# A change to a kernel

A Trainium2 kernel in Tile. Each change is traced through the code before it is run; then its result is given, and at the end why.

## The inputs

From the reference program:

~~~python
D_MODEL = 2048
BATCH = 1
SEQ = 512
DEPTH = 1
MLA_HEADS = 16
QK_NOPE_DIM = 128
QK_ROPE_DIM = 64
V_HEAD_DIM = 128
Q_LORA_RANK = 768
KV_LORA_RANK = 512
ROPE_THETA = 10000.0
Q_BLOCK = 128
MLA_WIDTH = MLA_HEADS * V_HEAD_DIM
SGU_GROUPS = 16
SGU_CHUNK = 128
SGU_WIDTH = D_MODEL
SGU_GROUP_DIM = SGU_WIDTH // SGU_GROUPS
NORM_EPS = 1e-6
IN_SPLITS = (Q_LORA_RANK, KV_LORA_RANK, QK_ROPE_DIM, MLA_WIDTH,
             SGU_WIDTH, SGU_WIDTH, SGU_WIDTH, D_MODEL, D_MODEL)
IN_WIDTH = sum(IN_SPLITS)
kernel_name = "hybrid_mla_sgu_gated_block"
_drawn_inputs = setup_inputs
def setup_inputs(seed: int = 0) -> dict:
    key = jax.random.key(seed)
    ks = jax.random.split(key, 16)
    L, D = DEPTH, D_MODEL
    f32 = jnp.float32
    def nrm(k, shape, fan_in, mult=1.0):
        return jax.random.normal(k, shape, f32) * (mult * fan_in ** -0.5)
    def gain(k, shape):
        return 1.0 + 0.01 * jax.random.normal(k, shape, f32)
    x = jax.random.normal(ks[0], (BATCH, SEQ, D), f32)
    c = jax.random.normal(ks[1], (BATCH, D), f32)
    positions = jnp.broadcast_to(jnp.arange(SEQ, dtype=jnp.int32)[None], (BATCH, SEQ))
    return {
        "x": x,
        "c": c,
        "positions": positions,
        "attn_norm_g": gain(ks[2], (L, D)),
        "w_ada": nrm(ks[3], (L, D, 3 * D), D, 0.1),
        "b_ada": 0.01 * jax.random.normal(ks[4], (L, 3 * D), f32),
        "w_in": nrm(ks[5], (L, D, IN_WIDTH), D),
        "q_norm_g": gain(ks[6], (L, Q_LORA_RANK)),
        "w_uq": nrm(ks[7], (L, Q_LORA_RANK, MLA_HEADS * (QK_NOPE_DIM + QK_ROPE_DIM)), Q_LORA_RANK),
        "kv_norm_g": gain(ks[8], (L, KV_LORA_RANK)),
        "w_ukv": nrm(ks[9], (L, KV_LORA_RANK, MLA_HEADS * (QK_NOPE_DIM + V_HEAD_DIM)), KV_LORA_RANK),
        "sgu_norm_g": gain(ks[10], (L, SGU_WIDTH)),
        "w_spatial": nrm(ks[11], (L, SGU_GROUPS, SGU_CHUNK, SGU_CHUNK), SGU_CHUNK),
        "b_spatial": 1.0 + 0.02 * jax.random.normal(ks[12], (L, SGU_GROUPS, SGU_CHUNK), f32),
        "w_out": nrm(ks[13], (L, D, D), D),
        "final_norm_g": gain(ks[14], (D,)),
    }
def setup_inputs(seed=0):
    import zlib
    import numpy as np
    out = dict(_drawn_inputs(seed))
    spreads = {}
    factors = {'attn_norm_g': 8.0,
     'b_ada': 8.0,
     'q_norm_g': 8.0,
     'w_uq': 8.0,
     'kv_norm_g': 8.0,
     'w_ukv': 8.0,
     'sgu_norm_g': 8.0,
     'w_spatial': 3.948,
     'b_spatial': 8.0,
     'final_norm_g': 5.574}
    for name, (base, spread) in spreads.items():
        noise = np.random.default_rng([zlib.crc32(name.encode()), seed]).standard_normal(out[name].shape)
        drawn = base * np.exp(spread * noise) if base else spread * noise
        out[name] = __import__('jax').numpy.asarray(drawn.astype(out[name].dtype))
    for name, factor in factors.items():
        out[name] = (out[name] * factor).astype(out[name].dtype)
    return out
~~~

## The kernel

This version passes the check below. Parts that the changes do not touch are left out, as marked.

~~~python
import math
from contextlib import ExitStack
import numpy as np
import concourse.bass as bass
import concourse.tile as tile
from concourse import mybir
from concourse.masks import make_identity
from concourse._compat import with_exitstack
F32 = mybir.dt.float32
F32R = mybir.dt.float32r
BF16 = mybir.dt.bfloat16
I32 = mybir.dt.int32
AF = mybir.ActivationFunctionType
ALU = mybir.AluOpType
AX = mybir.AxisListType
PSUM = bass.MemoryType.PSUM
P = 128
D = 2048
S = 512
KC = D // P
NB = S // P
H = 16
EPS = 1e-6
SCALE = 1.0 / math.sqrt(192.0)
NEG = -1.0e30
GW = 1024
# ... lines 27 to 47 left out
class Stream:
# ... lines 49 to 51 left out
        self.his, self.los = ([(pool, tag + e, pad, None) for pool, tag in parts] for e, pad in zip("hl", PAD))
        self.next_raw = self.next_hi = self.next_lo = 0
        self.limit = None
        self.src, self.raw, self.hi, self.hl, self.early = [], {}, {}, {}, set()
        self.n_dma = self.n_cast = self.n_low = 0
        self.before = {}
        self.held, self.look = 0, len(raws)
    def add(self, ap, n, to=None, off=SAME, fetch=None, after=-1, fine=False):
        self.src.append((ap, n, to, off, fetch, after, fine))
        return len(self.src) - 1
    def dma_to(self, i):
        i = min(i, len(self.src) - 1 if self.limit is None else self.limit)
        while self.n_dma <= i:
            k = self.n_dma
            ap, n, _, _, fetch, after, fine = self.src[k]
# ... lines 67 to 71 left out
            if ap is not None:
# ... lines 73 to 75 left out
                if isinstance(tags, str):
                    tile_ = pool.tile([P, GW], F32, tag=tags, name=f"{tags}_{k}")
# ... lines 78 to 86 left out
            self.raw[k] = fetch(t) if fetch else t
            self.n_dma += 1
    def more_raws(self, raws):
        self.raws = self.raws[self.next_raw:] + self.raws[:self.next_raw] + raws
        self.next_raw = len(self.raws) - len(raws)
    def tile(self, k, e, which, turn):
# ... lines 93 to 96 left out
        return pool.tile([P, GW + pad], F32R, tag=tag, name=f"{tag}_{k}")[:, o:o + GW]
    def pieces(self, k):
        n, fine = self.src[k][1], self.src[k][6]
        sls = [slice(0, n // 2), slice(n // 2, n)] if fine else [slice(0, n)]
        raw = self.raw[k]
        return [(sl, raw[0][:, sl] if len(raw) == 1 else raw[e]) for e, sl in enumerate(sls)]
    def cast_to(self, i):
        i = min(i, len(self.src) - 1)
        while self.n_cast <= i:
            k = self.n_cast
            self.dma_to(k)
            to = self.src[k][2]
            if to is not None:
                self.hi[k] = to()
            else:
# ... lines 112 to 119 stand in the diff
            k = self.n_low
            self.cast_to(k)
            hi, lo = self.hi.pop(k)
# ... lines 123 to 130 stand in the diff
            self.hl[k] = (hi, lo)
    def get(self, i, ahead=1, cast=None):
        self.split_to(i + ahead)
        if cast is not None:
            self.cast_to(cast)
        self.dma_to(self.n_low - 1 + self.look)
        return self.hl.pop(i)
@with_exitstack
def trunk_layer(ctx, tc, xT, xn, c, vecs, pos, wada, w1, w2, wv, wv3, wv4, wh, wh15, wq, wqr, wk, wvv, wo, wsT, bsp, gfin, out,
                dbg=None):
    nc = tc.nc
    ACT, DVE, PE, DMA = nc.scalar, nc.vector, nc.tensor, nc.sync
    LEFT, RIGHT = "left", "right"
    def tt(out, in0, in1, op):
        DVE.tensor_tensor(out=out, in0=in0, in1=in1, op=op)
    def stt(out, in0, scalar, in1, op0, op1, **kw):
        DVE.scalar_tensor_tensor(out=out, in0=in0, scalar=scalar, in1=in1, op0=op0, op1=op1, **kw)
    def ts(out, in0, s1, s2, op0, op1=None):
        if op1 is None:
            DVE.tensor_scalar(out=out, in0=in0, scalar1=s1, scalar2=None, op0=op0)
        else:
            DVE.tensor_scalar(out=out, in0=in0, scalar1=s1, scalar2=s2, op0=op0, op1=op1)
    def mm3(ps, ah, al, bh, bl, start, stop):
        PE.matmul(ps, ah, bh, start=start, stop=False)
        PE.matmul(ps, ah, bl, start=False, stop=False)
        PE.matmul(ps, al, bh, start=False, stop=stop)
    def hilo(hi, lo, src):
        ACT.copy(hi, src)
        tt(lo, src, hi.bitcast(F32), ALU.subtract)
    def pool(name, side=LEFT, **kw):
        return tc.tile_pool(name=name, bufs=1, side=side, reuse_waits="tile", **kw)
# ... lines 162 to 168 left out
    def nt(p, shape, dt, tag, **kw):
        uid[0] += 1
        return p.tile(shape, dt, tag=tag, name=f"{tag}_{uid[0]}", **kw)
    def bcast(src, n):
        return bass.AP(tensor=src.tensor, offset=src.offset, ap=[[0, P], [1, n]])
# ... lines 174 to 179 left out
    ws = Stream(nc, [(wp, f"wraw{i}") for i in range(3)], [(wp, f"w{i}") for i in range(2)])
# ... lines 181 to 189 left out
    DVE.tensor_copy(ones, one.broadcast_to([P, P]))
    eps = nt(cst, [P, 1], F32, "eps")
    nc.gpsimd.memset(eps, EPS)
# ... lines 193 to 198 left out
    dot0 = nt(cst, [P, 4], F32, "dot0")
    bias = nt(cst, [P, 13], F32, "bias")
    rx = nt(latp.p, [P, S], F32, "rx")
    ssv = nt(cst, [P, NB, 5], F32, "ssv")
    rv = nt(cst, [P, NB], F32, "rv")
    cosT = nt(latp.p, [P, S], F32, "cosT")
    sinT = nt(latp.p, [P, S], F32, "sinT")
    dram = ctx.enter_context(tc.tile_pool(name="dram", bufs=1, space=bass.MemoryType.DRAM))
    def scratch(name, shape):
        return dram.tile(shape, F32, name=name, tag=name)
    gate_row = scratch("gate_row", [KC, P])
    c_row = scratch("c_row", [1, D])
    v_d = scratch("v_d", [NB, P, D])
    kr_d = scratch("kr_d", [NB, P, 64])
    lat_d = [scratch(f"lat_d{i}", [P, S]) for i in range(13)]
# ... lines 214 to 219 stand in the diff
        PE.matmul(ps, ones, hi, start=True, stop=False)
        PE.matmul(ps, ones, lo, start=False, stop=True)
        return ps
    def rstd_from(out, ssq, n):
        ACT.activation(out, ssq, AF.Sqrt, bias=eps, scale=1.0 / n)
        DVE.reciprocal(out=out, in_=out)
    g1 = [ws.add(w1[k], GW) for k in range(KC)]
# ... lines 227 to 230 left out
    def onto(t, src):
        nc.gpsimd.dma_start(t, src, accum_op=ALU.add)
    def both(t, src):
        w = t[0].shape[-1]
        for e, half in enumerate(t):
            onto(half, src[:, e * w:(e + 1) * w])
        return t
    def chain_load(i, c, n):
        chain[i] = t = nt(c1[0].p, [P, GW], F32, f"raw{4 + i}")
# ... lines 240 to 264 left out
    gq, gr, gk, gvv = {}, {}, {}, {}
# ... lines 266 to 268 left out
    def add_raw(i):
        g, n = gv[steps.index(("b", "6", i))], 2 * VW["b"]
        ws.dma_to(g)
        for c, t in zip(cut([chain[i]], n), cut(ws.raw[g], n)):
            tt(c, c, t, ALU.add)
        ws.raw[g] = [chain[i][:, :n]]
        ws.early.add(g)
        ws.held -= 1
    def add_22(c, i):
        g3, g7, n = gv[steps.index((c, "3", i))], gv[steps.index((c, "7", i))], 2 * VW[c]
        ws.dma_to(g3)
        for t, u in zip(cut(ws.raw[g3], n), cut(ws.raw[g7], n)):
            tt(t, t, u, ALU.add)
    ws.limit = gv[-1]
    gr[0] = ws.add(wqr[0], 768)
    gq[0] = ws.add(wq[0], 768)
    gk[0] = ws.add(wk[0], 512)
    gvv[0] = ws.add(wvv[0], 1024, off=VALUES)
    for h in range(1, H):
        gq[h] = ws.add(wq[h], 768)
        if h % 2 == 1 and h + 1 < H:
            gr[(h + 1) // 2] = ws.add(wqr[(h + 1) // 2], 768)
        gk[h] = ws.add(wk[h], 512)
# ... lines 292 to 316 stand in the diff
        r = ws.get(i, ahead, cast)
        fs, pend[:] = pend[:run], pend[run:]
        for f in fs:
            f()
        return r
    hp = Scope("hT", side=RIGHT)
    ada = Scope("ada", side=RIGHT)
# ... lines 324 to 326 left out
    ring, n_bank = list(range(8)), [0]
    def bank_at(k):
        return nt(psp.p, [P, S], F32, f"ps{k}")
    def bank():
        n_bank[0] += 1
        return bank_at(ring[(n_bank[0] - 1) % len(ring)])
    cact = nt(ada.p, [P, D], F32, "cact")
    quarters = [slice(q * S, (q + 1) * S) for q in range(4)]
    halves = (slice(0, D // 2), slice(D // 2, D))
    crow = nt(ada.p, [CR, 4, D // CR], F32, "wada", bufs=4)
    csplit = nt(ada.p, [P, 2, D // CR], F32R, "wada", bufs=4)
    pick = nt(ada.p, [P, CR, P], F32R, "wada", bufs=4)
    DVE.tensor_copy(csplit, zeros.unsqueeze(2).broadcast_to([P, 2, D // CR]))
    DMA.dma_start(crow[:, 0], c.rearrange("a (r n) -> (a r) n", r=CR))
    DVE.tensor_copy(pick, ident[:, 0:CR].unsqueeze(2).broadcast_to([P, CR, P]))
# ... lines 342 to 348 left out
        for sl in (halves if j == KC else (slice(0, D),)):
# ... lines 350 to 360 left out
    def load_before(granule, f, *a):
        ws.before.setdefault(granule, []).append(lambda: f(*a))
# ... lines 363 to 384 left out
        for _ in range(n):
# ... lines 386 to 389 left out
    for q in range(4):
        for r in range(per):
            sl = slice(r * (S // per), (r + 1) * (S // per))
            for e in range(2):
                PE.matmul(cps[q][:, sl], pick[:, q * per + r], csplit[:, e], start=e == 0, stop=e == 1)
    for q, sl in enumerate(quarters):
# ... lines 396 to 402 left out
    for j in range(KC):
# ... lines 404 to 407 left out
        if j > 1:
            wH, wL = get(g1[j], ahead=0)
# ... lines 410 to 415 left out
        if j < 2:
            wH, wL = get(g1[j], ahead=0)
# ... lines 418 to 420 left out
        cols = [slice(m * P, (m + 1) * P) for m in range(8)]
# ... lines 422 to 436 left out
    def fix_to(n, between=None):
# ... lines 438 to 448 left out
        cols = slice(js[0], n_fix)
# ... lines 450 to 469 left out
    PE.matmul(pr, ones.bitcast(F32), ssx, start=True, stop=True)
    ACT.activation(rx, pr, AF.Sqrt, bias=eps, scale=1.0 / D)
    ps2 = [bank() for _ in range(5)]
    for j in range(KC):
        wH, wL = get(g2[j])
        for m in range(5):
            sl = slice(m * P, (m + 1) * P)
# ... lines 477 to 482 left out
        pend.append(lambda m=m: ACT.copy(lat[8 + m], ps2[m]))
    sums, early = {}, {}
    left, right = slice(0, S // 2), slice(S // 2, S)
# ... lines 486 to 494 left out
    def split_41(j):
        tags = [(c1[0].p, f"e{2 * j + e}") if j < 4 else (xp.p, f"x{2 * j + e}") for e in range(2)]
        hi, lo = pair_41[j] = [nt(pl, [P, S], F32R, tag) for pl, tag in tags]
# ... lines 498 to 507 left out
        for dst, src in leaving:
# ... lines 509 to 513 left out
    def keep(p, tag, ps, w=S, bufs=1):
        t = nt(p, [P, S], F32, tag, bufs=bufs)
        ACT.copy(t[:, :w], ps)
        return t
# ... lines 518 to 523 left out
    def evac_v(n):
        w, c0 = D - V0["v"], V0["v"]
        pl, tag, bufs = (xq.p, "sq", 2) if n < 2 else (latp.p, ("cosT", "sinT")[n % 2], 1)
# ... lines 527 to 535 left out
    def square_of_v(c, n, which):
        t, junk = kept_v.pop((c + which, n))
        row, col = n + 2 * (which[0] == "2"), int(which[1]) - 1
        ACT.activation(junk, t[:, :VW[c]], AF.Square, accum_out=ssv[:, row, (1 if c == "a" else 3) + col:(2 if c == "a" else 4) + col])
    WHERE = {"b1": ("cosT", "sinT"), "a6": ("lat8", "lat3"), "a2": ("lat12", "lat0"), "ay": ("cosT", "sinT"), "b6": ("lat8", "lat9"), "b2": ("lat10", "lat0"),
             "b3": ("lat3", "lat12")}
    def keep_v(c, p, n):
        pl, tag, bufs = (latp.p, WHERE[c + p][n], 1) if c + p in WHERE else (xq.p, "sq", 2)
# ... lines 544 to 577 left out
        key = c + ("y" if p in "124" else p)
# ... lines 579 to 644 left out
        return get(gv[t_], ahead=int(t_ < n_steps - 1), cast=gv[min(t_ + 2, n_steps - 1)], **kw)
# ... lines 646 to 651 left out
        wH, wL = get_step(t_, run=2 if t_ == 0 else 1)
# ... lines 653 to 672 left out
        DVE.tensor_reduce(out=rv, in_=ssv, axis=AX.X, op=ALU.add)
# ... lines 674 to 715 left out
    parts = [(wp, "w0"), (c1[0].p, "w2"), (wp, "w1")]
# ... lines 717 to 721 left out
        eng = dict(accum_op=ALU.add) if add else {}
# ... lines 723 to 734 left out
    def add(k, q, r):
        tt(raws[k, q], raws[k, q], raws[k, r], ALU.add)
    def split(s, cast):
        p, k = order[s]
        src = raws[k, {1: 11, 6: 11, 2: 11, 4: 11, 3: 12, 7: 22, 5: 21}[p]]
        pl, tag = parts[s % 3]
        off, pad = (GATES, PAD) if pl is wp else ((16, 0), (48, 16))
        hi, lo = (nt(pl, [P, GW + n], F32R, tag + e)[:, o:o + GW] for e, n, o in zip("hl", pad, off))
        split_of[s] = hi, lo
        if cast:
            ACT.copy(hi, src)
        return hi, lo, src
# ... lines 747 to 781 left out
    for k, pair in enumerate(PAIRS):
# ... lines 783 to 791 left out
        for s, (ty, _) in ((max(at_[4], w_slot(k) - 1), pair[0]), (max(at_[3], at_[7]), pair[1])):
# ... lines 793 to 836 left out
        ps = bank_for(p, k)[:, :256]
# ... lines 838 to 846 left out
            def c11():
                t = res[k, "a"][:, left]
                tt(t, ps, t, ALU.add)
# ... lines 850 to 874 left out
        DMA.dma_start(br, bass.AP(tensor=bsp.tensor, offset=bsp.offset + p * 2 * P, ap=[[0, P], [P, 2], [1, P]]))
# ... lines 876 to 928 left out
        q, ks, src = shares[i]
# ... lines 930 to 935 left out
        q, ks, _ = shares[i]
        raw, w = share_raw.pop(i), S // len(ks)
# ... lines 938 to 953 left out
        DVE.tensor_reduce(out=bias[:, m0:m0 + n], in_=turned.pop(m0)[:, :n * P].rearrange("p (n w) -> p n w", n=n),
                          axis=AX.X, op=ALU.add)
# ... lines 956 to 982 left out
        def frac(src, k, first=False):
# ... lines 984 to 1032 left out
    for i, (q, ks, _) in enumerate(shares):
# ... lines 1034 to 1058 left out
        pl = bank()
        PE.matmul(pl, ones.bitcast(F32), ss[0], start=True, stop=True)
# ... lines 1061 to 1063 left out
        DVE.reciprocal(out=o, in_=o)
# ... lines 1065 to 1075 left out
        ACT.activation(s_, t, AF.Sigmoid, bias=b_)
# ... lines 1077 to 1152 left out
    def gate_load(n, p, tile):
        q, j = divmod(n, KC)
        if ("c", q) not in gp:
            gp["c", q] = nt(p, [P, S], F32, "cq")
            DMA.dma_start(gp["c", q], bass.AP(tensor=c_row.tensor, offset=c_row.offset + q * S, ap=[[0, P], [1, S]]))
        gp[n] = tile()
        DMA.dma_start(gp[n], wada[2 * KC + j][:, q * S:(q + 1) * S])
# ... lines 1160 to 1182 left out
    def to_attention():
# ... lines 1184 to 1187 left out
        bp = Scope("B")
        tp = bp.p
# ... lines 1190 to 1192 left out
    last = slot_of[n_pairs - 1]
# ... lines 1194 to 1197 left out
        ws.limit = gr[0] + n
# ... lines 1199 to 1205 left out
    bp = tp = None
    for s in range(-4, 0):
        done[0] = s
        wH, wL = get_step(n_steps + s, run=0)
# ... lines 1210 to 1217 left out
    ws.raws, ws.look = [(wp, f"wraw{i}") for i in range(3)], 3
    ws.next_raw = 2
    ws.his, ws.next_hi, ws.next_lo = [(wp, f"w{i}h", PAD[0], None) for i in range(2)], 1, 1
# ... lines 1221 to 1240 left out
    for s, (p, k) in enumerate(order):
# ... lines 1242 to 1246 left out
        ps, rt_, (wH, wL) = bank_for(p, k), rights[p], split_of.pop(s)
        cols = [slice(c * P, (c + 1) * P) for c in range(8)]
        first = p in (1, 5, 6)
        for c in range(8):
            xh, xl = rt_(c)
# ... lines 1252 to 1257 left out
    ws.limit = None
# ... lines 1259 to 1261 left out
    assert not [1 for e in events.values() if any(e.values())]
    for i in (8, 9):
        lat_split(i)
    place, kept = {}, {}
# ... lines 1266 to 1271 left out
    def at(name, dt, shape=(P, S)):
        if isinstance(place[name], str):
            return nt(latp.p, list(shape), dt, place[name])
        i, e = place[name]
        if i not in kept:
            kept[i] = parts_tiles(i)
        t = kept[i][e]
        return t if dt is F32R else t.bitcast(F32)
    krh, krl = at("krh", F32R), at("krl", F32R)
    hilo(krh, krl, kr[0])
    ring[:], n_bank[0] = [3, 4, 5, 6, 7, 1, 2], 0
    c1[0].close()
    ga = Scope("G")
    g2p = Scope("G2")
# ... lines 1286 to 1305 stand in the diff
        if meanwhile:
            meanwhile()
        ps = bank()
        for k in range(6):
            sl = slice(k * P, (k + 1) * P)
            mm3(ps, wH[:, sl], wL[:, sl], lh[k], ll[k], k == 0, k == 5)
        qh, ql = at("qh", F32R), at("ql", F32R)
        q0 = nt(full.p, [P, P], F32, "q0")
        ACT.copy(q0, ps[:, :P])
        hilo(qh[:, P:], ql[:, P:], ps[:, P:])
        qt[h] = (qh, ql, q0)
    def rproj(p):
        wH, wL = get(gr[p])
        ps = bank_at(0)
        for k in range(6):
            sl = slice(k * P, (k + 1) * P)
            mm3(ps, wH[:, sl], wL[:, sl], lh[k], ll[k], k == 0, k == 5)
        return ps
    def rfinish(p, src, m2):
# ... lines 1325 to 1327 left out
        lo_, hi_ = slice(0, 64), slice(64, 128)
        ACT.copy(a[lo_], r[lo_])
        ACT.copy(b[hi_], r[hi_])
        tt(a[hi_], r[lo_], a[lo_].bitcast(F32), ALU.subtract)
        tt(b[lo_], r[hi_], b[hi_].bitcast(F32), ALU.subtract)
        qs[2 * p], qs[2 * p + 1] = a, b
    def kproj(h):
        wH, wL = get(gk[h])
        ps = bank()
        for k in range(4):
            sl = slice(k * P, (k + 1) * P)
# ... lines 1339 to 1346 left out
    def vproj(p):
        wH, wL = get(gvv[p])
        pss = []
        for t2 in range(2):
            ps = bank().rearrange("p (n w) -> p n w", n=2)
            for n in range(2):
                tk = slice((2 * t2 + n) * P, (2 * t2 + n + 1) * P)
                for k in range(4):
                    sl = slice(k * 256, (k + 1) * 256)
                    mm3(ps[:, n], lh[6 + k][:, tk], ll[6 + k][:, tk], wH[:, sl], wL[:, sl], k == 0, k == 3)
            pss.append(ps)
        def finish():
# ... lines 1359 to 1369 left out
    def scores(h):
# ... lines 1371 to 1374 left out
        dst = {3: s3, 2: s2[:, :384], 1: s1[:, :256], 0: s1[:, 256:384]}
# ... lines 1376 to 1386 left out
    def softmax(dst, between=None):
# ... lines 1388 to 1410 left out
    def transposes(pr_, js):
        w = sum((NB - j) * P for j in js)
        ps = bank()[:, :w]
# ... lines 1414 to 1420 left out
        parts = {}
        o = 0
        for j in js:
            n = (NB - j) * P
            parts[j] = (th[:, o:o + n], tl[:, o:o + n])
            o += n
        def finish():
            n = w - P * (NB - 1 in js)
            if n < w:
                parts[NB - 1] = nt(full.p, [P, P], F32, "p3")
                ACT.copy(parts[NB - 1], ps[:, n:])
            hilo(th[:, :n], tl[:, :n], ps[:, :n])
            return parts
        return finish
    mh, ml = [None] * H, [None] * H
    def pv(h, parts):
        ps = bank()
        hc = slice((h % 2) * P, (h % 2 + 1) * P)
        for j in range(NB):
            if j < NB - 1:
                vh, vl = vv[h // 2][j // 2]
                mm3(ps[:, j * P:], vh[:, j % 2, hc], vl[:, j % 2, hc], parts[j][0], parts[j][1], j == 0, False)
# ... lines 1443 to 1463 stand in the diff
    gp.clear()
    def gate_dots(h):
        for n in pieces[h] if h < len(pieces) else ():
            gate_dot(n)
# ... lines 1468 to 1474 stand in the diff
        row = nt(tp, [P, S], F32, "sig", bufs=3)[:KC, :P]
        DVE.tensor_copy(row, pg[:KC, :P])
        DMA.dma_start(gate_row, row)
    merging = []
    for h in range(2):
        fetch(h)
    rps = rproj(0)
    m2 = at("m2", F32)
    swapped(m2, rps)
    qproj(0)
    ps = kproj(0)
    kfinish(0, ps)
# ... lines 1487 to 1527 stand in the diff
            gate_to_row()
        if not odd and 2 * pair < H:
            m2 = at("m2", F32)
            swapped(m2, rps)
        if more and odd:
# ... lines 1533 to 1746 stand in the diff
    ga.close()
    bp.close()
def kernel(**inputs):
    import concourse.bacc as _bacc
    from concourse.bass_utils import run_bass_kernel_spmd as _run
    arrays = layouts(inputs)
    nc = _bacc.Bacc("TRN2", target_bir_lowering=False, num_devices=1)
    aps = {n: nc.dram_tensor(f"in_{n}", a.shape, mybir.dt.from_np(a.dtype), kind="ExternalInput").ap()
           for n, a in arrays.items()}
    aps["out"] = nc.dram_tensor("out_0", (NB, P, D), F32, kind="ExternalOutput").ap()
    with tile.TileContext(nc) as tc:
        trunk_layer(tc, **aps)
    r = _run(nc, [{f"in_{n}": a for n, a in arrays.items()}], core_ids=[0])
    return r.results[0]["out_0"].reshape(1, S, D)
def layouts(inputs):
    A = {k: np.asarray(v) for k, v in inputs.items()}
# ... lines 1763 to 1767 left out
    put("xn", x.reshape(NB, P, D))
# ... lines 1769 to 1788 left out
    put("wo", colgroups(A["w_out"][0], 4))
# ... lines 1790 to 1802 left out
~~~

## The check

Each version is built for the chip and then run in the instruction-level simulator with its race detector on. The run must end, and the outputs must be finite and agree with the reference within bounds. A version can fail by a data race, a semaphore race, a deadlock, NaN or inf, wrong values, a read of memory that it has not written, or a refusal by the build. The simulator fills memory that was never written with NaN and refuses most reads of bytes that still belong to an earlier tile. Tile gives a tile its slot at its first write; tiles of one tag take their slots in the order in which the code first writes them, while other ready work may be reordered; a deadlock over slots is found when the kernel is built. The race detector takes semaphore waits and drains, with what follows from them, as order. Queue order serves between TensorE's matmuls and transposes, except in the row-tile case below; on another engine it does not order a compute instruction's write after an earlier compute instruction's read, whatever the distance. It also counts as data races, when nothing orders them, two engines on one PSUM bank and 32-partition quadrant, reads included; two matmuls from different row tiles of one tiling mode into one bank and quadrant; and two Pool instructions in which different Q7 cores both read or both write the same 16 partitions, the cores being counted from each operand's start partition. A wait on an engine's compute instruction covers its earlier compute instructions. Most reads of SBUF or PSUM bytes last written under another tensor's name are refused, padding included.

## Change 1, to the kernel above

~~~diff
--- before.py
+++ after.py
@@ -112,8 +112,9 @@
                 self.hi[k] = self.tile(k, 0, self.his, self.next_hi), None
                 self.next_hi = (self.next_hi + 1) % len(self.his)
             self.n_cast += 1
-            for sl, src in self.pieces(k):
-                self.nc.scalar.copy(self.hi[k][0][:, sl], src)
+            for e, (sl, src) in enumerate(self.pieces(k)):
+                hi = self.hi[k][0]
+                self.nc.scalar.copy(hi[e] if isinstance(hi, list) else hi[:, sl], src)
     def split_to(self, i):
         i = min(i, len(self.src) - 1)
         while self.n_low <= i:
@@ -123,8 +124,9 @@
             if lo is None:
                 lo = self.tile(k, 1, self.los, self.next_lo)
                 self.next_lo = (self.next_lo + 1) % len(self.los)
-            for sl, src in self.pieces(k):
-                self.nc.vector.tensor_tensor(out=lo[:, sl], in0=src, in1=hi[:, sl].bitcast(F32), op=ALU.subtract)
+            for e, (sl, src) in enumerate(self.pieces(k)):
+                h, l = (hi[e], lo[e]) if isinstance(hi, list) else (hi[:, sl], lo[:, sl])
+                self.nc.vector.tensor_tensor(out=l, in0=src, in1=h.bitcast(F32), op=ALU.subtract)
             self.n_low += 1
             self.held -= self.src[k][0] is not None and k not in self.early
             del self.raw[k]
@@ -214,6 +216,7 @@
     rope_d = scratch("rope_d", [3, P, P])
     latn_d = [scratch(f"latn_d{i}", [P, S]) for i in range(10)]
     out_d = {t: [scratch(f"{t}_d{i}", [8, P, S]) for i in range(2)] for t in "gt"}
+    token_d = {t: [scratch(f"tok{t}_{j}", [P, S]) for j in range(8)] for t in "VU"}
     lat = [nt(latp.p, [P, S], F32, f"lat{i}") for i in range(13)]
     def row_sum(hi, lo):
         ps = bank()
@@ -292,25 +295,33 @@
         if h % 2 == 0:
             gvv[h // 2] = ws.add(wvv[h // 2], 1024, off=VALUES)
     dp = [None]
+    spare = {}
     def last_tiles(i):
-        return [nt(dp[0].p, [P, GW], F32R, f"V{2 * i + e}") for e in range(2)]
-    sums_d = {p: [scratch(f"sum{p}_{i}", [P, GW + 16])[:, :GW] for i in range(4)] for p in "6324"}
+        return [[nt(spare[e], [P, S], F32R, f"{'bg'[e]}{2 * i + k}") for k in range(2)] for e in range(2)]
+    sums_d = {(c, p): [scratch(f"sum{c}{p}_{i}", [P, GW + 16])[:, :GW] for i in range(4)] for c in "ab" for p in "6324"}
     def weight_sums():
-        rounds = [[] for _ in range(24)]
-        for i in range(4):
-            d = {p: t[i] for p, t in sums_d.items()}
-            first, last, low, under = wo[0, i], wo[1, 4 + i], wo[0, 4 + i], wo[1, i]
-            for n, dst, src, add in ((0, "6", first, False), (0, "3", under, False), (1, "6", under, True), (1, "3", last, True),
-                                     (3, "2", d["3"], False), (4, "2", first, True), (6, "4", d["2"], False), (7, "4", low, True)):
-                rounds[5 * i + n].append((d[dst], src, add))
+        rounds = [[] for _ in range(H)]
+        for m in range(8):
+            cs, i = "ab"[m % 2], m // 2
+            d = {p: sums_d[cs, p][i] for p in "6324"}
+            left_, right_ = (wo[2 * (m % 2) + e] for e in range(2))
+            r = 3 * m // 2
+            for n, dst, src, add in ((0, "6", left_[i], False), (0, "3", right_[i], False),
+                                     (1, "6", right_[i], True), (1, "3", right_[4 + i], True), (1, "2", left_[i], False),
+                                     (2, "2", d["3"], True), (2, "4", left_[4 + i], False), (3, "4", d["2"], True)):
+                rounds[r + n].append((d[dst], src, add))
         return rounds
-    go = {(cg, i): ws.add(wo[cg, i], GW) for cg in (2, 3) for i in range(8)}
-    for p in "1672345":
-        for i in range(2 if p == "5" else 0, 4):
-            if p in "157":
-                go[p, i] = ws.add(wo[int(p == "7"), i + 4 * (p != "1")], GW, to=(lambda i=i: last_tiles(i)) if p == "5" else None)
-            else:
-                go[p, i] = ws.add(sums_d[p][i], GW)
+    go = {}
+    blocks = [(p[0], p[1], i) for p in "1a 1b 5a 6a 6b 2a 2b 3a 3b 4a 4b 7a 7b".split() for i in range(4)]
+    LAST_AT = (35, 39, 43, 47)
+    for s, (p, cs, i) in enumerate(blocks):
+        if p in "157":
+            go[p, cs, i] = ws.add(wo[2 * (cs == "b") + (p == "7"), i + 4 * (p != "1")], GW)
+        else:
+            go[p, cs, i] = ws.add(sums_d[cs, p][i], GW)
+        if s in LAST_AT:
+            i = LAST_AT.index(s)
+            go["5", "b", i] = ws.add(wo[2, 4 + i], GW, to=lambda i=i: last_tiles(i), fine=True)
     seq = list(go.values())
     pend = []
     def get(i, ahead=1, run=1, cast=None):
@@ -1286,20 +1297,14 @@
     full = Scope("full")
     gt, vt = [None] * H, [None] * H
     def fetch(h):
-        vt[h] = nt(bp.p, [P, S], F32, f"b{h}")
-        DMA.dma_start(vt[h], out_d["t"][h // 8][h % 8])
+        if h == H - 1:
+            vt[h] = nt(bp.p, [P, S], F32, f"b{h}")
+            DMA.dma_start(vt[h], out_d["t"][h // 8][h % 8])
         gt[h] = nt((ga if h < 8 else g2p).p, [P, S], F32, f"g{h}")
         DMA.dma_start(gt[h], out_d["g"][h // 8][h % 8])
     for h in range(2, H):
         load_before(gk[h], fetch, h)
     rounds = weight_sums()
-    def sums_round(h):
-        nc.gpsimd.tensor_copy(dot0[:, 0:1], gt[h][:, 0:1])
-        for n in (2 * h, 2 * h + 1):
-            for dst, src, add in rounds[n] if n < len(rounds) else ():
-                nc.gpsimd.dma_start(dst, src, accum_op=ALU.add if add else ALU.bypass)
-    for h in range(H - 4):
-        load_before(gk[h + 2], sums_round, h)
     qt, kt, vv, qs = {}, {}, {}, {}
     def qproj(h, meanwhile=None):
         wH, wL = get(gq[h])
@@ -1443,21 +1448,38 @@
             else:
                 PE.matmul(ps[:, j * P:], vv[h // 2][2][:, hc], parts[j], start=False, stop=True)
         return ps
+    late = []
+    def token_sums(j, v):
+        u = nt(tp, [P, S], F32, "sig", bufs=3)
+        tt(u, mh[j].bitcast(F32), ml[j].bitcast(F32), ALU.add)
+        tt(v[:, right], u[:, right], v[:, right], ALU.subtract)
+        tt(u[:, right], u[:, left], u[:, right], ALU.subtract)
+        tt(u[:, left], v[:, right], u[:, left], ALU.subtract)
+        tt(v[:, left], u[:, left], v[:, left], ALU.add)
+        nc.gpsimd.dma_start(token_d["V"][j], v)
+        nc.gpsimd.dma_start(token_d["U"][j], u)
     def merge_a(h, ps):
         m = nt(tp, [P, S], F32, "sig", bufs=3)
         tt(m, ps, gt[h], ALU.mult)
+        if h < H - 1:
+            onto(m, out_d["t"][h // 8][h % 8])
+        else:
+            tt(m, m, vt[h], ALU.add)
+        for dst, src, add in rounds[h]:
+            nc.gpsimd.dma_start(dst, src, accum_op=ALU.add if add else ALU.bypass)
         def finish():
-            tt(m, m, vt[h], ALU.add)
             mh[h] = nt(bp.p, [P, S], F32R, f"b{h}")
             ml[h] = nt((ga if h < 8 else g2p).p, [P, S], F32R, f"g{h}")
             hilo(mh[h], ml[h], m)
-        merging.append(finish)
+            if h >= 8:
+                token_sums(h - 8, m)
+        late.append(finish)
     def merge(n=None):
         fs, merging[:] = merging[:n], merging[n:] if n else []
         for f in fs:
             f()
     pieces, n = [], 2 * KC
-    for w in (3, 2, 3, 2, 3, 3) * 2:
+    for w in (4,) * 8:
         pieces.append(range(n, n + w))
         n += w
     assert n == 4 * KC
@@ -1468,7 +1490,7 @@
         gate_loads(h + 1)
     def gate_loads(h):
         for i, n in enumerate(pieces[h] if h < len(pieces) else ()):
-            gate_load(n, full.p, lambda: nt(full.p, [P, S], F32, f"ga{i}"))
+            gate_load(n, full.p, lambda: nt(bp.p, [P, S], F32, f"b{12 + i}"))
     def gate_to_row():
         pg = bank_at(0)
         PE.transpose(pg[:KC, :P], gate, ident)
@@ -1487,41 +1509,68 @@
     rfinish(0, rps, m2)
     vproj(0)
     gate_loads(0)
-    pso = None
-    def out_granule(cg, i, banks, **kw):
-        wH, wL = get(go[cg, i], **kw)
+    pbank = {}
+    def out_right(p, c):
+        if p in "67":
+            pair, tk = (V[c][:, 0], V[c][:, 1]), right if p == "6" else left
+        elif p in "23":
+            pair, tk = U[c], left if p == "2" else right
+        else:
+            c += 0 if p == "1" else 8
+            pair, tk = (mh[c], ml[c]), right if p == "4" else left
+        return [t[:, tk] for t in pair]
+    def out_block(p, i, n, w, ps, o=0, m=S):
         for k in range(2):
-            j = 2 * i + k
-            sl = slice(k * 512, (k + 1) * 512)
-            for n in range(NB):
-                tk = slice(n * P, (n + 1) * P)
-                mm3(banks[n], mh[j][:, tk], ml[j][:, tk], wH[:, sl], wL[:, sl], j == 0, j == H - 1)
+            c = 2 * i + k
+            xh, xl = out_right(p, c)
+            wh_, wl_ = (t[k] if isinstance(t, list) else t[:, k * S:(k + 1) * S] for t in w)
+            tk = slice(n * P, (n + 1) * P)
+            for e, (x_, w_) in enumerate(((xh, wh_), (xh, wl_), (xl, wh_))):
+                PE.matmul(ps[:, o:o + m], x_[:, tk], w_[:, o:o + m], start=c == 0 and e == 0 and p in "165", stop=c == 7 and e == 2,
+                          skip_group_check=True)
+    OPENS = {("1", "a"): (0, 1), ("1", "b"): (2, 3), ("5", "a"): (6, 7), ("6", "a"): (4, 5), ("6", "b"): (6, 7)}
+    def bank_key(p, c):
+        return c + ("z" if p in "67" else "w" if p == "5" else "y")
+    def run_granule(s):
+        p, c, i = blocks[s]
+        g = go[p, c, i]
+        w = get(g, cast=min(g + 2, len(ws.src) - 1) if s >= 6 else None)
+        key = bank_key(p, c)
+        if i == 0 and (p, c) in OPENS:
+            pbank[key] = [bank_at(k) for k in OPENS[p, c]]
+        for n in range(2):
+            out_block(p, i, n, w, pbank[key][n])
+    seq_first = go["1", "a", 0]
+    def finish_late():
+        for f in late:
+            f()
+        late.clear()
     for h in range(H):
         if h == H - 1:
             ring[:], n_bank[0] = [4, 5, 6, 7], 0
         dst = scores(h)
         more, odd = h + 1 < H, h % 2 == 1
         pair = h // 2 + 1
-        first = go[2, 0] if not more else gr[pair] if not odd and 2 * pair < H else None
+        first = seq_first if not more else gr[pair] if not odd and 2 * pair < H else None
         pr_ = softmax(dst, (lambda: ws.split_to(first)) if first is not None else None)
         if more:
-            qproj(h + 1, lambda: merge(1 if h == H - 2 else None))
+            qproj(h + 1, merge)
             if not odd and 2 * pair < H:
                 rps = rproj(pair)
                 gate_dots(h)
         else:
-            pso = [bank_at(k) for k in range(NB)]
-            for i in range(2):
-                out_granule(2, i, pso)
+            for s in range(4):
+                run_granule(s)
         parts_ = {}
         for js in ((0,), (1,), (2, 3)):
             parts_.update(transposes(pr_, js)())
         if more:
             kps = kproj(h + 1)
             kfinish(h + 1, kps)
-        else:
-            merge()
-            out_granule(2, 2, pso)
+        finish_late()
+        if not more:
+            for s in range(4, 6):
+                run_granule(s)
         ops = pv(h, parts_)
         merge_a(h, ops)
         if h == H - 2:
@@ -1533,214 +1582,182 @@
             rfinish(pair, rps, m2)
             vproj(pair)
             gate_dots(h)
-    merge()
+    finish_late()
+    assert not merging
     full.close()
     hp.close()
     latp.close()
+    spare.update({0: bp.p, 1: ga.p})
     dp[0] = Scope("out", side=RIGHT)
     dpp = dp[0].p
     ssy = nt(dpp, [P, NB, 5], F32, "ssy")
     ry = nt(dpp, [P, 12], F32, "ry")
     nt(dpp, [P, GW], F32R, "w2h")
-    for i in range(2):
-        nt(dpp, [P, S], F32, f"k{i}")
+    ktile = [nt(dpp, [P, S], F32, f"k{i}") for i in range(4)]
+    V = [nt(dpp, [P, 2, S], F32R, f"V{j}") for j in range(8)]
     grow = nt(dpp, [P, D], F32, "gbc")
     gfb = nt(dpp, [P, D], F32, "gfb")
-    yp = nt(dpp, [P, NB, GW], F32, "yp")
-    ys = [None] * NB
-    load_before(go[2, 7], lambda: (DMA.dma_start(grow, bcast(gate_row, D)), DMA.dma_start(gfb, bcast(gfin, D))))
-    for n in range(NB):
-        load_before(go[3, n], lambda n: DMA.dma_start(yp[:, n], xn[n][:, GW:]), n)
-    for i in range(4):
+    ys = [[nt(dpp, [P, GW], F32, f"y{c}{n}") for n in range(NB)] for c in "ab"]
+    for i in range(3):
         nt(dpp, [P, GW], F32, f"ch{i}")
-    ws.more_raws([(dpp, f"ch{i}") for i in range(4)])
-    ws.look = 7
-    U, ub, V = {}, {}, {}
-    def out_sums(j):
-        if j % 2 == 0:
-            U[j // 2] = nt(dpp, [P, 2, S], F32, f"ys{j // 2}")
-        u, v = U[j // 2][:, j % 2], nt(tp, [P, S], F32, "sig", bufs=3)
-        tt(u, mh[j].bitcast(F32), ml[j].bitcast(F32), ALU.add)
-        tt(v, mh[j + 8].bitcast(F32), ml[j + 8].bitcast(F32), ALU.add)
-        tt(v[:, right], u[:, right], v[:, right], ALU.subtract)
-        tt(u[:, right], u[:, left], u[:, right], ALU.subtract)
-        tt(u[:, left], v[:, right], u[:, left], ALU.subtract)
-        tt(v[:, left], u[:, left], v[:, left], ALU.add)
-        V[j] = nt(dpp, [P, 2, S], F32R, f"V{j}")
-        hilo(V[j][:, 0], V[j][:, 1], v)
-    def split_u(j):
-        ub[j] = nt(bp.p, [P, S], F32R, f"b{j}"), nt(ga.p, [P, S], F32R, f"g{j}")
-        hilo(*ub[j], U[j // 2][:, j % 2])
-    def out_right(p, c):
-        if p in "67":
-            pair, tk = (V[c][:, 0], V[c][:, 1]), right if p == "6" else left
-        elif p in "23":
-            pair, tk = ub[c], left if p == "2" else right
-        else:
-            c += 0 if p == "1" else 8
-            pair, tk = (mh[c], ml[c]), right if p == "4" else left
-        return [t[:, tk] for t in pair]
-    def out_block(p, i, n, w, ps, o=0, m=S):
-        for k in range(2):
-            c = 2 * i + k
-            xh, xl = out_right(p, c)
-            sl = slice(k * S + o, k * S + o + m)
-            tk = slice(n * P, (n + 1) * P)
-            for e, (x_, w_) in enumerate(((xh, w[0]), (xh, w[1]), (xl, w[0]))):
-                PE.matmul(ps[:, o:o + m], x_[:, tk], w_[:, sl], start=c == 0 and e == 0 and p in "165", stop=c == 7 and e == 2,
-                          skip_group_check=True)
-    pbank = {}
-    held = {}
-    def hold(name, n, ps, pl, tag):
-        held[name, n] = t = nt(pl, [P, S], F32, tag, bufs=3 if tag == "sig" else 1)
-        ACT.copy(t, ps)
-    def add_row(y, cols, t, out_):
-        tt(out_, t, grow[:, cols], ALU.mult)
-        tt(y, out_, y, ALU.add)
-    def square(junk, y, n, part):
-        ACT.activation(junk, y, AF.Square, accum_out=ssy[:, n, part:part + 1])
+    U = [None] * 8
+    def place_y(n, q):
+        return ys[q // 2][n][:, q % 2 * S:(q % 2 + 1) * S]
     def sig_():
         return nt(tp, [P, S], F32, "sig", bufs=3)
-    def plain_row(n, cg):
-        ps, y = pso[cg - 2][n], yp[:, n, (cg - 2) * S:(cg - 1) * S]
-        add_row(y, quarters[cg], ps, sig_())
-        if cg == 2:
-            square(ps, y, n, 0)
-        else:
-            at_out((17, 18, 29, 30)[n], square, ps, y, n, 1)
-    def weigh(t, cols, eng=None):
-        (eng or DVE).tensor_tensor(out=t, in0=t, in1=gfb[:, cols], op=ALU.mult)
-    def c11(n):
-        add_row(ys[n][:, :S], quarters[0], pbank["y"][n], sig_())
-    def difference(n, a, b):
-        tt(b, a, b, ALU.subtract)
-    def corner_row(n, name, junk):
-        t, y = held.pop(name), ys[n][:, S:]
-        add_row(y, quarters[1], t, t)
-        at_out((34, 35, 39, 38)[n], square, junk, y, n, 2)
-    def c21(n):
-        ps, y = pbank["y"][n - 2], ys[n][:, :S]
-        add_row(y, quarters[0], ps, sig_())
-        square(ps, y, n, 3)
-    def row_load(n):
-        ys[n] = nt(dpp, [P, GW], F32, f"ys{n}")
-        DMA.dma_start(ys[n], xn[n][:, :GW])
-    def early_load(i):
-        early[i] = nt(dpp, [P, GW], F32, f"ys{2 + i}")
-        DMA.dma_start(early[i], wo[0, 4 + i])
-    def early_split(i):
-        raw, (hi, lo) = early[i], last_tiles(i)
-        hilo(hi, lo, raw)
-        early[i] = hi, lo
-    def row_sum_of(n):
-        r = ry[:, n:n + 1]
-        DVE.tensor_reduce(out=r, in_=ssy[:, n, 0:4], axis=AX.X, op=ALU.add)
-        ACT.activation(r, r, AF.Sqrt, bias=eps, scale=1.0 / D)
-    todo, early = {}, [None, None]
+    todo = {}
     def at_out(s, f, *a):
         todo.setdefault(s, []).append(lambda: f(*a))
+    def token_load(t, j):
+        if t == "U":
+            U[j] = nt(bp.p, [P, S], F32R, f"b{j}"), nt(ga.p, [P, S], F32R, f"g{j}")
+        raw = U[j][1] if t == "U" else V[j][:, 1]
+        DMA.dma_start(raw.bitcast(F32), token_d[t][j])
+    def token_split(t, j):
+        hi, lo = U[j] if t == "U" else (V[j][:, 0], V[j][:, 1])
+        hilo(hi, lo, lo.bitcast(F32))
+    def row_load(c, n):
+        DMA.dma_start(ys[c][n], xn[n][:, c * GW:(c + 1) * GW])
+    def add_row(n, q, src, t):
+        y = place_y(n, q)
+        tt(t, src, grow[:, quarters[q]], ALU.mult)
+        tt(y, t, y, ALU.add)
+    def square(s, n, q, junk):
+        y, part = place_y(n, q), ssy[:, n, q:q + 1]
+        at_out(s, lambda: ACT.activation(junk, y, AF.Square, accum_out=part))
+    def weigh(n, q):
+        y = place_y(n, q)
+        tt(y, y, gfb[:, quarters[q]], ALU.mult)
+    kept = {}
+    def keep(name, ps, tile_):
+        kept[name] = tile_
+        ACT.copy(tile_, ps)
+    def corner_22(s, c, n):
+        q = 2 * "ab".index(c) + 1
+        t = kept.pop((c, "y", n))
+        tt(t, pbank[c + "z"][n], t, ALU.subtract)
+        add_row(2 + n, q, t, t)
+        square(s + 1, 2 + n, q, t)
+    def corner_12(s, c, n):
+        q = 2 * "ab".index(c) + 1
+        t = kept.pop((c, "y12", n))
+        tt(t, pbank[c + "z"][n], t, ALU.subtract)
+        add_row(n, q, t, t)
+        square(s + 1, n, q, t)
+    def corner_21(s, c, n):
+        q, t = 2 * "ab".index(c), sig_()
+        add_row(2 + n, q, pbank[c + "y"][n], t)
+        square(s + 1, 2 + n, q, t)
+    def corner_11(s, n):
+        t = kept.pop(("a", "y1", n))
+        tt(t, pbank["aw"][n], t, ALU.add)
+        add_row(n, 0, t, t)
+        square(s + 1, n, 0, t)
+    rs = [ry[:, n:n + 1] for n in range(NB)]
+    def row_sum_of(n):
+        DVE.tensor_reduce(out=rs[n], in_=ssy[:, n, 0:4], axis=AX.X, op=ALU.add)
+        ACT.activation(rs[n], rs[n], AF.Sqrt, bias=eps, scale=1.0 / D)
+        DVE.reciprocal(out=rs[n], in_=rs[n])
+    def by_act(n, q, w=S):
+        y = place_y(n, q) if w == S else ys[q // 2][n]
+        ACT.activation(y, y, AF.Copy, scale=rs[n])
+        DMA.dma_start(out[n][:, q * S:q * S + w], y)
+    def by_dve(n, q, fused=False, queue=DMA):
+        y = place_y(n, q)
+        if fused:
+            stt(y, y, rs[n], gfb[:, quarters[q]], ALU.mult, ALU.mult)
+        else:
+            ts(y, y, rs[n], None, ALU.mult)
+        queue.dma_start(out[n][:, quarters[q]], y)
+    def end_row(n):
+        by_act(n, 0, GW)
+        by_dve(n, 2, True)
+        by_act(n, 3)
+    for j in range(6):
+        token_load("V", j)
+    DMA.dma_start(grow, bcast(gate_row, D))
+    ws.more_raws([(dpp, f"ch{i}") for i in range(3)])
+    ws.look = 6
+    a, b = ws.next_hi, 1 - ws.next_hi
+    ws.his, ws.next_hi = [(dpp, "w2h", 0, 0), ws.his[a], ws.his[b]], 0
+    for n in range(2):
+        at_out(6 + n, row_load, 0, n)
+        at_out(13 + n, row_load, 1, n)
+        at_out(22 + n, row_load, 0, 2 + n)
+        at_out(26 + n, row_load, 1, 2 + n)
+    at_out(16, lambda: DMA.dma_start(gfb, bcast(gfin, D)))
     for j in range(8):
-        at_out((4, 5, 6, 7, 12, 13, 14, 15)[j], out_sums, j)
-        at_out((18, 18, 19, 19, 20, 20, 21, 22)[j], split_u, j)
-    for n in range(NB):
-        at_out(8 + n, plain_row, n, 2)
-        at_out((16, 17, 28, 29)[n], plain_row, n, 3)
-        at_out((9, 10, 11, 11)[n], weigh, yp[:, n, :S], quarters[2])
-        at_out((21, 23, 30, 31)[n], weigh, yp[:, n, S:], quarters[3])
-        at_out((20, 20, 35, 32)[n], row_load, n)
+        if j >= 6:
+            at_out(j, token_load, "V", j)
+        at_out(8 + j // 2, token_split, "V", j)
+        at_out(9 + j // 2, token_load, "U", j)
+        at_out((14, 15, 16, 16, 17, 18, 18, 19)[j], token_split, "U", j)
     for n in range(2):
-        at_out(22, early_load, n)
-        at_out(24 + n, c11, n)
-        at_out(26 + n, early_split, n)
-        at_out(32, lambda n=n: difference(n, pbank["z"][n], held["y12", n]))
-        at_out(33 + n, lambda n=n: corner_row(n, ("y12", n), pbank["z"][n]))
-        at_out(35 + 4 * n, lambda n=n: weigh(ys[n][:, S:], quarters[1], nc.gpsimd if n else None))
-        at_out(36, lambda n=n: difference(n, held["z6", n], held["y123", n]))
-        at_out(38 - n, lambda n=n: corner_row(2 + n, ("y123", n), held["z6", n]))
-    at_out(34, lambda: ACT.activation(ry[:, 11:12], eps, AF.Sqrt))
-    at_out(39, lambda: weigh(ys[3][:, S:], quarters[1], nc.gpsimd))
-    for n in range(2):
-        at_out(23, lambda n=n: hold("z6", n, pbank["z"][n], dpp, f"k{n}"))
-        at_out(31, lambda n=n: hold("y12", n, pbank["y"][n], tp, "sig"))
-        at_out(35, lambda n=n: hold("y123", n, pbank["y"][n], tp, "sig"))
-    pso = [pso, None]
-    for s in range(3, 40):
-        if s == 8:
-            pso[1] = [bank_at(4 + k) for k in range(NB)]
-        if s == 13:
-            a, b = ws.next_hi, 1 - ws.next_hi
-            ws.his, ws.next_hi = [(dpp, "w2h", 0, 0), ws.his[a], ws.his[b]], 0
-        if s < 16:
-            out_granule(2 + s // 8, s % 8, pso[s // 8], cast=seq[s + 2] if s >= 13 else None)
-        else:
-            p, i = "167234"[s // 4 - 4], s % 4
-            w = get(seq[s], cast=seq[s + 2])
-            key = "z" if p in "67" else "y"
-            if i == 0 and p in "16":
-                pbank[key] = [bank_at(k + 4 * (p == "6")) for k in range(2)]
-            for n in range(2):
-                out_block(p, i, n, w, pbank[key][n])
+        at_out(9, lambda n=n: keep(("a", "y1", n), pbank["ay"][n], sig_()))
+        at_out(12 + n, corner_11, 12 + n, n)
+        at_out(15 + 2 * n, lambda n=n: add_row(n, 2, pbank["by"][n], sig_()))
+        for e, c in enumerate("ab"):
+            at_out(24 + 4 * e, lambda c=c, n=n, e=e: keep((c, "y12", n), pbank[c + "y"][n], nt(dpp, [P, S], F32, f"k{2 * e + n}")))
+            at_out(32 + 4 * e, lambda c=c, n=n: keep((c, "y", n), pbank[c + "y"][n], sig_()))
+            at_out(32 + 4 * e + n, corner_22, 32 + 4 * e + n, c, n)
+            at_out(40 + 4 * e + n, corner_21, 40 + 4 * e + n, c, n)
+        at_out(48 + n, corner_12, 48 + n, "a", n)
+        at_out(20 + n, weigh, n, 0)
+        at_out(34 + n, weigh, 2 + n, 1)
+        at_out(38 + n, weigh, 2 + n, 3)
+        at_out(42 + n, weigh, 2 + n, 0)
+        at_out(46, row_sum_of, 2 + n)
+        at_out(47 + n, end_row, 2 + n)
+        at_out(50 + n, weigh, n, 1)
+    at_out(21, lambda: ACT.activation(ry[:, 11:12], eps, AF.Sqrt))
+    wl = []
+    for s in range(6, len(blocks)):
+        run_granule(s)
+        if s in LAST_AT:
+            wl.append(get(go["5", "b", len(wl)]))
         fs = todo.get(s, [])
         while fs:
             fs.pop(0)()
-    assert not any(todo.values())
-    wl = early + [get(seq[40]), get(seq[41], 0)]
-    for n in (2, 3):
-        c21(n)
-    for n in (2, 3):
-        row_sum_of(n)
-        w = GW if n == 2 else S
-        weigh(ys[n][:, :w], slice(0, w), nc.gpsimd)
-    rs = [ry[:, n:n + 1] for n in range(NB)]
-    for n in (2, 3):
-        DVE.reciprocal(out=rs[n], in_=rs[n])
-    ACT.activation(yp[:, 2], yp[:, 2], AF.Copy, scale=rs[2])
-    DMA.dma_start(out[2][:, GW:], yp[:, 2])
-    nc.gpsimd.tensor_scalar(out=yp[:, 3], in0=yp[:, 3], scalar1=rs[3], scalar2=None, op0=ALU.mult)
-    nc.gpsimd.dma_start(out[3][:, GW:], yp[:, 3])
-    half = S // 2
-    def last_product(n, b, o, w):
+    lasts = (0, 0, 0, S), (1, 1, 0, S // 2), (2, 1, S // 2, S // 2)
+    def last_product(b, n, o, w):
         ps = bank_at(b)
         for i in range(4):
             out_block("5", i, n, wl[i], ps, o, w)
         return ps[:, o:o + w]
-    def last_row(n, ps, part, o, w):
-        y, t = ys[n][:, o:o + w], sig_()[:, :w]
-        add_row(y, slice(o, o + w), ps, t)
-        square(t, y, n, 3 + part)
-    def known_sum(n, parts):
-        DVE.tensor_reduce(out=rs[n], in_=ssy[:, n, 0:parts], axis=AX.X, op=ALU.add)
-        ts(rs[n], rs[n], 1.0 / D, EPS, ALU.mult, ALU.add)
-    def last_columns(n, part, o):
-        ACT.activation(rs[n], ssy[:, n, 3 + part:4 + part], AF.Sqrt, bias=rs[n], scale=1.0 / D)
+    ps = [last_product(*part) for part in lasts]
+    for n in range(2):
+        corner_12(52, "b", n)
+    for f in todo.pop(53):
+        f()
+    assert not any(todo.values())
+    def last_row(n, ps, o, w, part):
+        y, t = ys[1][n][:, o:o + w], sig_()[:, :w]
+        tt(t, ps, grow[:, GW + o:GW + o + w], ALU.mult)
+        tt(y, t, y, ALU.add)
+        ACT.activation(t, y, AF.Square, accum_out=ssy[:, n, part:part + 1])
+    def known_sum(n, k):
+        r = ry[:, 4 + n:5 + n]
+        DVE.tensor_reduce(out=r, in_=ssy[:, n, k], axis=AX.X, op=ALU.add)
+        return r
+    def close_sum(n, rest, part):
+        ts(rs[n], rest, 1.0 / D, EPS, ALU.mult, ALU.add)
+        ACT.activation(rs[n], ssy[:, n, part:part + 1], AF.Sqrt, bias=rs[n], scale=1.0 / D)
         DVE.reciprocal(out=rs[n], in_=rs[n])
-        y = ys[n]
-        stt(y[:, o:S], y[:, o:S], rs[n], gfb[:, o:S], ALU.mult, ALU.mult)
-        if o:
-            ACT.activation(y[:, :o], y[:, :o], AF.Copy, scale=rs[n])
-        DMA.dma_start(out[n][:, :S], y[:, :S])
-        first = yp[:, n, :S]
-        ACT.activation(first, first, AF.Copy, scale=rs[n])
-        (ACT if n else DMA).dma_start(out[n][:, GW:GW + S], first)
-    def other_columns(n):
-        for y, q in ((ys[n][:, S:], 1), (yp[:, n, S:], 3)):
-            ts(y, y, rs[n], None, ALU.mult)
-            DMA.dma_start(out[n][:, quarters[q]], y)
-    ps = [last_product(0, 2, 0, S), last_product(1, 3, 0, half), last_product(1, 6, half, half)]
-    known_sum(0, 3)
-    last_row(0, ps[0], 0, 0, S)
-    ts(ys[2], ys[2], rs[2], None, ALU.mult)
-    DMA.dma_start(out[2][:, :GW], ys[2])
-    last_columns(0, 0, 0)
-    last_row(1, ps[1], 0, 0, half)
-    other_columns(0)
-    ACT.activation(ys[3], ys[3], AF.Copy, scale=rs[3])
-    DMA.dma_start(out[3][:, :GW], ys[3])
-    weigh(ys[1][:, :half], slice(0, half))
-    known_sum(1, 4)
-    last_row(1, ps[2], 1, half, half)
-    last_columns(1, 1, half)
-    other_columns(1)
+    tt(ssy[:, 0, 0:1], ssy[:, 0, 0:1], ssy[:, 0, 1:2], ALU.add)
+    tt(ssy[:, 0, 0:1], ssy[:, 0, 0:1], ssy[:, 0, 3:4], ALU.add)
+    last_row(0, ps[0], 0, S, 2)
+    close_sum(0, ssy[:, 0, 0:1], 2)
+    by_dve(0, 2, True)
+    by_act(0, 0, GW)
+    by_dve(0, 3, True)
+    last_row(1, ps[1], 0, S // 2, 2)
+    rest = known_sum(1, slice(0, 4))
+    last_row(1, ps[2], S // 2, S // 2, 4)
+    close_sum(1, rest, 4)
+    by_dve(1, 2, True)
+    by_act(1, 0, S)
+    by_dve(1, 3, True, ACT)
+    by_dve(1, 1)
     psp.close()
     dp[0].close()
     g2p.close()
~~~

### Trace

**Step 1, the diff in order.**
- `cast_to` and `split_to`: hi and lo may now be lists of halves.
- `token_d`: 16 DRAM scratches [P, S], for "V" and "U".
- `last_tiles`: halves on tags `b{..}` and `g{..}`. `sums_d` is keyed by column half, `weight_sums` has 16 rounds, and `go` is built from 52 `blocks` plus four late granules.
- `fetch` loads `vt` for head 15 only, and `sums_round` is removed.
- `token_sums`, `merge_a`, `late`: sums of heads go to DRAM; `onto` adds `out_d["t"]`.
- `pieces` is `(4,) * 8`, and gate tiles move to `b12`..`b15`.
- `out_right`, `out_block`, `run_granule`: PSUM banks 0 to 7 through `OPENS`.
- Head loop: granules 0 to 5 run in head 15.
- Tail: new tiles `y{c}{n}`, `V{j}`, `k{i}`, a new `todo` schedule, and new row sums and stores.

**Step 2, list halves in the stream.** Does `hi, lo = self.hi.pop(k)` still unpack? `last_tiles` returns `[[hi0, hi1], [lo0, lo1]]`, so yes. With `fine=True` and n = 1024, `pieces` gives slices 0:512 and 512:1024, and `hi[e]` is [P, 512]. The shapes agree. The DMA part of `fine` is in lines left out.

**Step 3, granule order.** Blocks by `s`: 1a 0-3, 1b 4-7, 5a 8-11, 6a 12-15, 6b 16-19, 2a 20-23, 2b 24-27, 3a 28-31, 3b 32-35, 4a 36-39, 4b 40-43, 7a 44-47, 7b 48-51. Granule ("5","b",0) follows s = 35 and has stream index 36. At s = 34, `cast=min(g + 2, ...)` is 36, so `b0`, `b1` are asked for there. Their last holders `U[0]`, `U[1]` are read finally by 3b with i = 0 at s = 32, already issued. For i = 1, stream index 41 is cast at s = 38, and `b2`, `b3` were last read at s = 33. No circular wait appears. The three hi slots (`w2h` and two others) hold indices i to i + 2, and `look = 6` equals three wraw plus three ch.

**Step 4, weight sums.** For m = 7, r = 3 * 7 // 2 = 10 and the last round is 13, inside 16. "3" is written in n = 0 and completed in n = 1; "2" takes it in n = 2; "4" takes "2" in n = 3. Sources: "6" = left[i] + right[i], "3" = right[i] + right[4+i], the same sums as before. The first read is granule 12, in the tail, after every round in program order. That one is sound.

**Step 5, token sums and merges.** `finish` for h = 8 runs in head 9 and needs `mh[0]`, `ml[0]`, finished in head 1. The five operations on u and v repeat the removed `out_sums` with v = m. V and U for j = 7 go out in the last `finish_late()`, before the `token_load` calls. Reading `token_d` is a tile dependency that Tile tracks. `onto(m, ...)` is an accumulating DMA issued from Pool, which the Trainium skill gives as the only queue that can accumulate.

**Step 6, gate tiles.** Eight pieces of four make 32, and the assertion holds. Loads end with h = 7, before `vt[15]` or `mh[12]` want `b12`..`b15`.

**Step 7, banks.** 5a opens 6, 7 at s = 8; `corner_11` reads them at 12 and 13; 6b opens the same tags at 16. "ay" is copied at 9 before 2a at 20. "y12" is kept at 24 (a) and 28 (b), before 3a at 28 and 3b at 32, each copy being issued before or after the granule that stays off its bank. At s = 28, the copy for b comes after 3a's granule, which writes "ay", not "by". The y sums are kept at 32 and 36, before 4a at 36 (a) and 4b at 40 (b). "az" is P6 alone at 32 and P6 + P7 at 48. The corner algebra is intact.

**Step 8, space.** Old: w2h 4, k 4, gbc 8, gfb 8, yp 16, ch 16, ys 16, V 32 = 104 KiB. New: 4, k 8, 8, 8, y 32, ch 12, V 32 = 104 KiB. Nothing grows there.

**Step 9, squares against `weigh`.** Each corner queues its square with `at_out(s, ...)` for the next granule, at run time. Row 2, q0: corner at 40, square at 41, weigh at 42. Row 3, q0: 41, 42, 43. Row 3, q1: 33, 34, 35. Row 1, q1: 49, 50, 51. In all of these the square precedes the weighing.

**Step 10, squares against the row sum.** Do all four parts exist when `row_sum_of` reads them? It is queued by `at_out(46, row_sum_of, 2 + n)` during set-up, so `todo[46]` starts as [row_sum_of(2), row_sum_of(3)]. The writers of column 2 come from `at_out(40 + 4 * e + n, corner_21, ...)` with e = 1.
- n = 0: corner at 44, `square(45, 2, 2, t)`, run at 45. Row 2 is complete.
- n = 1: corner at 45, `square(46, 3, 2, t)`, appended at run time behind the two row sums in `todo[46]`.

`fs.pop(0)` takes from the front. So at s = 46 the DVE instruction `tensor_reduce(out=rs[n], in_=ssy[:, n, 0:4], ...)` with n = 3 is traced before the ACTIVATE whose `accum_out` is `ssy[:, 3, 2:3]`.

**Step 11, does anything fill that column earlier?** `ssy = nt(dpp, [P, NB, 5], F32, "ssy")` has no memset. Every printed write is the `accum_out` of a square or the row 0 additions. `ssy[:, 3, 2:3]` has one writer, that late square. Tile derives dependencies from program order, so the later square becomes a write after the read and cannot be moved in front. The reduce reads bytes never written in this tile. They lie in a right-side pool opened after `hp` and `latp` closed, so they are an earlier tile's bytes or unfilled NaN.

**Step 12, the remaining tail.** Rows 0 and 1 are better kept: `corner_12(52, "b", n)` queues squares at 53, run by `todo.pop(53)` before `known_sum`, and part 2 of row 1 is written by `last_row` first. No further fault is met.

**Step 13, weighing.** The reduce over row 3 at s = 46 precedes its column 2 on every schedule. The simulator should refuse that read. An earlier tile's bytes are the likelier, since the region was reused. The forecast is a failed check by a read of unwritten bytes of `ssy`.

Verdict before the run: it reads memory that it has not written, or goes out of bounds (chance of passing: 4 in 100).

### Result

The version read memory that it had not written, or went out of bounds.

~~~text
RuntimeError: Attempt to read data for sbuf tensor ssy_1978_16229 (id: 2048) accessed memory that's potentially conflicting with
  - cq_1609_13762 (line 173, id: 1691)
~~~

## Trying a fix

Steps 10 and 11 found it: the message's `ssy_1978_16229` is the tensor read, by row 3's `tensor_reduce` at s = 46; `cq_1609_13762` is the earlier tile, tag "cq", whose bytes column 2 still holds. Row 3's sum has to follow its last square.

~~~diff
--- before.py
+++ after.py
@@ -1707,5 +1707,5 @@
         at_out(38 + n, weigh, 2 + n, 3)
         at_out(42 + n, weigh, 2 + n, 0)
-        at_out(46, row_sum_of, 2 + n)
+        at_out(46 + n, row_sum_of, 2 + n)
         at_out(47 + n, end_row, 2 + n)
         at_out(50 + n, weigh, n, 1)
~~~

Row 3's sum now runs at s = 47, after the square traced at 46 has filled its last column, and before `end_row` for row 3 at 48. Row 2 keeps 46 and 47. No tile, slot or bank is added. Rows 0 and 1 form their sums after their squares. The remaining risk is a second fault in the rewritten tail or merges that this early stop hid, such as a race or wrong values; a pass is likelier. Chance of passing: 82 in 100.

The patched version passed the check.

The pass confirms that moving row 3's sum behind its last square ends the refused read; the patched version was not run on a chip. The patch cures the fault: the reduce now takes all four written columns. It gives up only the earlier place of row 3's sum, one granule sooner, and keeps the whole change. Running the square directly in `corner_21` would also put it ahead of the sum; that was not run.

## Why change 1 failed

Two rules decide it. From the code, each list in `todo` is first in, first out, and a square queued at run time stands behind the work queued for the same step at set-up. From the check, most reads of bytes that still belong to an earlier tile are refused, this `tensor_reduce`'s among them.

In the kernel before change 1, `c21(n)` called `square` directly, before the `row_sum_of` loop.

A chip would meet the fault too (not run): by the code, `rs[3]` would take whatever the column held instead of the quarter's sum of squares, and scale row block 3 wrongly.

The trace in hindsight. The forecast before the first run was right. Step 10 decided it, and step 11 showed that the column has no other writer. Recounted: corner at 45 and square at 46 for row 3; 44 and 45 for row 2; 104 KiB in both tail lists; the last sums round is 13. The result is the refused read that step 13 expected. Step 2 left the DMA part of `fine` to lines left out. The check found no second fault in the patched version.

To carry over. When a change queues work while a schedule is running, beside work queued at set-up, list each step's entries in insertion order. Check that every column of a reduction has its writer ahead of it, especially where a writer lands in the same step as the reduction, as the last row's square does here.
